# A change to a kernel

A Trainium2 kernel in raw Bass. Each change is traced through the code before it is run; then its result is given, and at the end why.

## The inputs

From the reference program:

~~~python
D_MODEL = 1024
BATCH = 1
SEQ = 512
DEPTH = 2
GRID_W = 64
CTX_LEN = 256
N_MIXERS = 2
NORM_EPS = 1e-6
DN_QK_HEADS = 8
DN_V_HEADS = 16
DN_HEAD_K = 128
DN_HEAD_V = 128
DN_KEY_DIM = DN_QK_HEADS * DN_HEAD_K
DN_VAL_DIM = DN_V_HEADS * DN_HEAD_V
DN_CONV_DIM = 2 * DN_KEY_DIM + DN_VAL_DIM
DN_CONV_K = 5
DN_CHUNK = 64
DN_IN_DIM = DN_CONV_DIM + DN_VAL_DIM + 4 * DN_V_HEADS
DT_MIN = 0.001
DT_MAX = 0.1
ATT_Q_HEADS = 8
ATT_KV_HEADS = 2
ATT_HEAD_DIM = 128
ATT_Q_DIM = ATT_Q_HEADS * ATT_HEAD_DIM
ATT_KV_DIM = ATT_KV_HEADS * ATT_HEAD_DIM
ATT_IN_DIM = ATT_Q_DIM + 2 * ATT_KV_DIM + ATT_Q_DIM
ATT_BLOCK = 128
ROPE_THETA = 10000.0
N_DN_LAYERS = (DEPTH + N_MIXERS - 1) // N_MIXERS
N_ATT_LAYERS = DEPTH // N_MIXERS
F32 = jnp.float32
DEPTH_2 = 1
N_MEM = 256
MAX_POS_OFFSET = 1024
BLOCK = 128
RMS_EPS = 1e-6
NEG_INF = -1e30
MLA_HEADS = 8
MLA_NOPE = 64
MLA_ROPE = 32
MLA_V = 64
MLA_QK_DIM = MLA_NOPE + MLA_ROPE
MLA_Q_RANK = 384
MLA_KV_RANK = 256
DIL_GROUPS = 3
def setup_inputs(seed=0):
    out = dict(first_inputs(seed))
    for name, value in second_inputs(seed + 1).items():
        if name != "x":
            out[name + "_2"] = value
    return out
def setup_inputs(seed=0):
    import zlib
    import numpy as np
    out = dict(_drawn_inputs(seed))
    spreads = {}
    factors = {'norm_g': 6.398,
     'dn_o_norm_g': 8.0,
     'att_q_norm_g': 8.0,
     'att_k_norm_g': 8.0,
     'mla_q_norm_2': 3.714,
     'g_mem_2': 3.301,
     'conv_b_2': 6.98}
    for name, (base, spread) in spreads.items():
        noise = np.random.default_rng([zlib.crc32(name.encode()), seed]).standard_normal(out[name].shape)
        drawn = base * np.exp(spread * noise) if base else spread * noise
        out[name] = __import__('jax').numpy.asarray(drawn.astype(out[name].dtype))
    for name, factor in factors.items():
        out[name] = (out[name] * factor).astype(out[name].dtype)
    return out
~~~

## The kernel

This version passes the check below. Parts that the changes do not touch are left out, as marked.

~~~python
import itertools
import math
from contextlib import ExitStack
import numpy as np
import concourse.bass as bass
from concourse import mybir
F32 = mybir.dt.float32
I32 = mybir.dt.int32
ALU = mybir.AluOpType
ACT = mybir.ActivationFunctionType
AX = mybir.AxisListType.X
MUL, ADD, SUB, MAX = ALU.mult, ALU.add, ALU.subtract, ALU.max
LN_SET = "natural_log_exp_and_others"
T_ALL, T_CTX, T_LAT = 768, 256, 512
T_PAD, HALF_PAD = 770, 385
EPS = 1e-6
STAGE = {word: stage for stage, words in {
    "mod": "mod sc mu0",
    "dn": "proj raw pads tap conv silu nrm turn v kn z pair osum osq ored orstd onrm fin y",
    "inv": "inv solve solved spread clean unit0 unit",
    "norms": "mu1 pre post ffn end",
    "qk": "qk qkn",
    "mla": "cq cqn ckv ckvn uq uk vm kr ang sin cos wkr0 km mla",
    "dil": "dil dil0 dil1 dil2 hp",
    "mem": "memq memk memv memn mem",
    "mix": "mix lse",
    "out": "gate branch merged wo",
}.items() for word in words.split()}
class Signals:
    def __init__(self, new_sem):
        self.new_sem, self.sems, self.counts, self.events = new_sem, {}, {}, {}
        self.engine, self.dry = None, True
    def of(self, engine):
        self.engine = engine
    def real(self):
        self.dry, self.counts = False, {}
    def count(self, event, sem, by):
        if sem not in self.sems:
            self.sems[sem] = self.new_sem(sem)
        self.counts[sem] = self.counts.get(sem, 0) + by
        if self.dry:
            assert event not in self.events, event
            self.events[event] = sem, self.counts[sem]
        assert self.events[event] == (sem, self.counts[sem]), event
        return self.sems[sem], by
    def mark(self, name, *which):
        return self.count((name, *which), self.engine + "_" + STAGE.get(name.split("_")[0], name.split("_")[0]), 1)
    def landed(self, name, *which):
        return self.count((name, *which), name, 16)
    def at(self, name, *which):
        if self.dry:
            return None, 0
        sem, value = self.events[(name, *which)]
        return self.sems[sem], value
class Issued:
    def then_inc(self, sem, by):
        return self
class Dry:
    def __init__(self):
        self.matmul = self.transpose = self.activation = self.tensor_tensor = self.issue
        self.tensor_scalar = self.scalar_tensor_tensor = self.tensor_copy = self.reciprocal = self.issue
        self.tensor_reduce = self.reduce_max = self.memset = self.dma_start = self.issue
        self.preload_act_table_set = self.issue
    def issue(self, *operands, **more):
        return Issued()
    def wait_ge(self, sem, value):
        pass
class Line:
    def __init__(self, e):
        self.e, self.met = e, {}
    def wait_ge(self, sem, value):
        if self.met.get(id(sem), 0) < value:
            self.met[id(sem)] = value
            self.e.wait_ge(sem, value)
class Tensor(Line):
    def __init__(self, e):
        super().__init__(e)
        self.matmul, self.transpose = e.matmul, e.transpose
class Vector(Line):
    def __init__(self, e):
        super().__init__(e)
        self.tensor_tensor, self.tensor_scalar, self.tensor_copy = e.tensor_tensor, e.tensor_scalar, e.tensor_copy
        self.scalar_tensor_tensor, self.reciprocal = e.scalar_tensor_tensor, e.reciprocal
        self.tensor_reduce, self.reduce_max, self.memset = e.tensor_reduce, e.reduce_max, e.memset
class Scalar(Line):
    def __init__(self, e):
        super().__init__(e)
        self.activation, self.dma_start = e.activation, e.dma_start
        self.preload_act_table_set = e.preload_act_table_set
class Pool(Line):
    def __init__(self, e):
        super().__init__(e)
        self.tensor_tensor, self.tensor_copy, self.memset = e.tensor_tensor, e.tensor_copy, e.memset
class Sync(Line):
    def __init__(self, e):
        super().__init__(e)
        self.dma_start = e.dma_start
def bc(ap, axis, shape):
    return ap.unsqueeze(axis).to_broadcast(shape)
# ... lines 100 to 106 stand in the diff
    a = np.zeros((128, NCONST), np.float32)
    i = np.arange(128)
    r, c = i[:, None], i[None, :]
    def put(name, value):
        a[:, slice(*CONST[name])] = value
    put("ident", np.eye(128))
    put("ones", 1.0)
    put("tri", np.concatenate([r <= c, r >= c], 1))
# ... lines 115 to 127 stand in the diff
        rot[64 + m, 80 + m] = 1.0
    put("perm96", rot)
    put("eps", EPS)
    put("lnq", math.log(128.0 ** -0.5))
    invf = np.zeros((128, 1), np.float32)
    f = np.float32(10000.0) ** (-np.arange(16, dtype=np.float32) / np.float32(16))
    invf[64:80, 0] = f
    invf[80:96, 0] = f
    put("invf", invf)
    return a
def join_table():
    r, eye = np.arange(128), np.tile(np.eye(64), (2, 1))
    return np.stack([np.concatenate([eye * ((r // b) % 2 == 1 - d)[:, None] for _ in range(4) for d in range(2)], 1)
                     for b in (16, 32)]).astype(np.float32)
def axial_tables():
    t = np.arange(512)
    row, col = (t // 64).astype(np.float32), (t % 64).astype(np.float32)
    inv = np.float32(10000.0) ** (-np.arange(0, 64, 2, dtype=np.float32) / np.float32(64))
# ... lines 146 to 152 stand in the diff
    r, c = i[:, None], i[None, :]
    slopes = np.exp2(-8.0 * np.arange(1, 13, dtype=np.float32) / 12).astype(np.float32)
    out = []
    def table(slope, dist, valid, dilation):
        out.append(np.where(valid, -slope * (dist * dilation).astype(np.float32), np.float32(NEG)))
    for h in range(4):
        table(slopes[3 * h], r + 128 - c, c >= r, 1)
        table(slopes[3 * h], r - c, r >= c, 1)
    for h in range(4):
        table(slopes[3 * h + 1], r - c, r >= c, 4)
    for h in range(4):
        table(slopes[3 * h + 2], r - c, (r >= c) & (r // 32 == c // 32), 16)
    out.append(np.zeros((128, 384)))
    out.append(np.where(r >= c, np.float32(0), np.float32(NEG)))
    return np.concatenate(out, 1).astype(np.float32)
VECS = {}
NVEC = 0
for _name, _w in [("ada_b", 48), ("norm_g", 16), ("conv", 160), ("cvec", 16), ("final_g", 8), ("qn_g", 1),
                  ("kn_g", 1), ("pre_mix", 8), ("b_gate", 24), ("mla_q", 3), ("mla_kv", 2), ("g_mem", 8),
                  ("post_mix", 8), ("pre_ffn", 8), ("conv_b", 44), ("conv_w", 132), ("post_ffn", 8), ("o_norm", 1)]:
    VECS[_name] = (NVEC, NVEC + _w)
    NVEC += _w
DN_OUT = [0, 1, 2, 3, 4, 5, 6, 7, 8, 9, 12, 13, 10, 11, 14, 15]
JOINS = [("p", 16), ("y", 16)] + [(what, 32) for what in ("x", "p", "y")] + [("x", 64), ("w", 64), ("y", 64)]
SEVEN = ("P1", "P2", "P6", "P5", "P7", "P3", "P4")
def dn_order():
    def project(j):
        return [("proj", j, n, part) for n in range(4) for part in range(4)]
    def conv(j, n, first=0, last=5):
        return [("conv", j, n, q) for q in range(first, last)]
    def unit(j, p, name):
        return [("pair", j, p, name, part) for part in range(2)]
    def norms(j, n):
        return [("norm_sq", j, n), ("norm", j, n), ("norm_x", j, n), ("turn", j, n)]
    def scaled(j, *chunks):
        return [(what, j, c) for c in chunks for what in ("qk", "at")]
    def masked(j):
        return [("pt", j, c) for c in (4, 2, 5, 0, 1, 3)]
    def grams(*chunks):
        return [x for c in chunks for x in (("spread", 0, c), ("exp", 0, c))]
    p = project(0)
    yield from p[:6]
    yield from conv(0, 0)
    yield from p[6:8]
    yield "ab", 0
    yield from conv(0, 1)
    yield from p[8:10]
    yield "ab", 1
    yield "silu", 0, 0, 1
    yield "norm_sq", 0, 0
    yield p[10]
    yield "ab", 2
    yield "norm", 0, 0
    yield p[11]
    yield "norm_x", 0, 0
    yield "norm_sq", 0, 1
    yield "ab", 3
    yield "ab", 4
    yield "norm", 0, 1
    yield p[12]
    yield "norm_x", 0, 1
    yield "kn", 0
    yield from grams(0, 1)
    yield p[13]
    z = unit(0, 2, "P1") + unit(0, 2, "P2")
    yield from (("gram", 0, 0), ("gram", 0, 1), *scaled(0, 0), p[14], *scaled(0, 1))
    yield from (*grams(4, 2), p[15])
    yield from (("gram", 0, 4), ("gram", 0, 2), *grams(3), *z[:1], *scaled(0, 4))
    yield from (*scaled(0, 2), ("gram", 0, 3), *z[1:3], *conv(0, 2, 0, 2), *scaled(0, 3), *grams(5), *conv(0, 2, 2, 3))
    yield from (*z[3:], ("gram", 0, 5), *scaled(0, 5), ("pair_add", 0, 2, "P2"), *conv(0, 2, 3), *unit(1, 0, "P1"), *conv(0, 3, 0, 2))
    for j in range(8):
        k = j + 1
        zh = [x for name in SEVEN for x in unit(j, 2, name)]
        def z_add(name):
            return [("pair_add", j, 2, name)]
        yield "clean", j
        if j < 7:
            yield from unit(k, 0, "P6") if j else unit(1, 0, "P2") + unit(1, 0, "P6")
            if j:
                yield "sum_o", j - 1
# ... lines 233 to 318 left out
        within, after, scale = ([[] for _ in range(6)] for _ in range(3))
# ... lines 320 to 376 left out
    at, live, free, pending = 0, [], list(range(lanes)), []
# ... lines 378 to 394 left out
        while pending and not any(row is x for x in live for row in pending[0][1]):
# ... lines 396 to 429 left out
def program(nc, D):
    ctx = ExitStack()
    with ctx:
        S = Signals(lambda name: ctx.enter_context(nc.semaphore(name)))
        at, mark, landed = S.at, S.mark, S.landed
        WORDS = 57232
        arena = ctx.enter_context(nc.sbuf_tensor("arena", [128, WORDS], F32))
        ps = ctx.enter_context(nc.psum_tensor("ps", [128, 8, 512], F32))
# ... lines 438 to 445 left out
        def K(name, a=0, b=None):
            lo, hi = CONST[name]
            return cst[:, lo + a:hi if b is None else lo + b]
# ... lines 449 to 451 left out
        ident, ones, eps = K("ident"), K("ones"), K("eps")
# ... lines 453 to 504 left out
        ada1, acc1 = ([arena[:, at_Yf + a:at_Yf + a + n] for a in where] for n, where in (
# ... lines 506 to 516 left out
        qT4, zT = take(8 * 512), take(8 * 512)
        kT2, vN2, ax = take(2 * T_ALL), take(6 * 256), take(1024)
        mark_n = top[0]
        sqb1, rsb = take(T_ALL), take(T_ALL)
# ... lines 521 to 536 left out
        posi, pos, ang, rn, rr2 = (take(512) for _ in range(5))
# ... lines 538 to 722 left out
        def partners(size, d):
            a = (size // 32) * 64 + d * 32
            return bc(K("join", a, a + 32).rearrange("p (b t) -> p b t", t=size), 1, [128, 4, 32 // size, size])
# ... lines 726 to 738 left out
        perm96 = cst[0:96, CONST["perm96"][0]:CONST["perm96"][1]]
# ... lines 740 to 970 left out
        def tensor_program(e):
            S.of("pe")
            emptied = {b: None for b in range(8)}
            def take_banks(*banks):
                for b in banks:
                    if emptied[b]:
                        e.wait_ge(*at(*emptied[b]))
            def leave_banks(event, *banks):
                for b in banks:
                    emptied[b] = event
# ... lines 981 to 1063 left out
            def ab(step):
# ... lines 1065 to 1076 left out
                elif step == 2:
                    e.wait_ge(*at("ab_g"))
                    take_banks(4, 5)
                    for d in range(2):
                        e.matmul(ps[:, 5, d * 96:d * 96 + 96].rearrange("p (c h) -> p c h", c=6),
                                 K("tri", d * 128, d * 128 + 128), gv[:, d], start=True, stop=True)
                        e.matmul(ps[:, 5, 192 + d * 96:192 + d * 96 + 96].rearrange("p (c h) -> p c h", c=6),
                                 K("strict", d * 128, d * 128 + 128), gv[:, d], start=True, stop=True)
# ... lines 1085 to 1277 left out
                    e.wait_ge(*at("scan_vn", j, s, d))
                    e.wait_ge(*at("inv_dve", j, c, "PT"))
                    for h in range(2):
                        a = place(c, d, h)
                        m = e.matmul(ps[:, 2, d * 256 + h * 128:d * 256 + h * 128 + 128], PT[:, a:a + 128],
                                     un(vn, 2 * d + h), start=True, stop=True)
                m.then_inc(*mark("scan_o_pe", j, s))
                leave_banks(("scan_o", j, s), 2)
            def finish(j):
                e.wait_ge(*at("onrm", j))
                take_banks(4, 5, 6)
                for h in range(2):
                    for c in range(6):
                        n = h * 6 + c
                        m = e.transpose(ps[:, 4 + n // 4, (n % 4) * 128:(n % 4) * 128 + 128],
                                        oF[:, c * 256 + h * 128:c * 256 + h * 128 + 128], ident)
                m.then_inc(*mark("fin_pe", j))
                leave_banks(("y", j), 4, 5, 6)
            def dn_out(n, k, parts):
                lhsT = slab("dn_out", n // 2)[:, (2 * k + n % 2) * 128:(2 * k + n % 2) * 128 + 128]
                e.wait_ge(*here("dn_out", n // 2))
                if k < 12:
                    first = max(0, k // 2 - 2) and k // 2
                    e.wait_ge(*at(f"in_y{first}", int(first == 4)))
                else:
                    e.wait_ge(*at("y", k // 2))
                for part in parts:
                    b = OUT[n % 3][part]
                    if k == 0:
                        take_banks(b)
                    o, x = (ps[:, b, 0:256], Y_CTX[k]) if part else (ps[:, b, :], Y_LAT[k])
                    m = e.matmul(o, lhsT, x, start=k == 0, stop=k == 15)
                if k == 15:
                    m.then_inc(*mark("dn_out_pe", n))
                    leave_banks(("dn_out_ev", n), *OUT[n % 3])
            for what, *which in dn_order():
                if what == "proj":
                    proj(*which)
                elif what == "out":
                    dn_out(*which)
                elif what == "ab":
                    ab(*which)
                elif what == "mod_k":
                    mod_k(*which)
                elif what == "mod_turn":
                    mod_turn(*which)
                elif what == "norm":
                    norm(*which)
                elif what == "turn":
                    turn(*which)
                elif what == "kn":
                    kn(*which)
                elif what == "pair":
                    pair_product(*which)
                elif what == "gram":
                    gram(*which)
                elif what == "x":
                    halves_x(*which[1:]) if which[0] == 64 else join_x(*which[1:])
                elif what == "p":
                    join_p(*which)
                elif what == "w":
                    halves_w(*which[1:])
                elif what == "y":
                    halves_y(*which[1:]) if which[0] == 64 else join_y(*which)
                elif what == "scan_s":
                    scan_s(*which)
                elif what == "scan_v":
                    scan_v(*which)
                elif what == "scan_u":
                    scan_u(*which)
                elif what == "scan_o":
                    scan_o(*which)
                elif what == "finish":
                    finish(*which)
            for n in range(2, 8):
                for k in range(16):
                    dn_out(n, k, (0, 1))
                for slab_ in ((), (), (0, 1), (2,), (3,), (4,), (5,), ())[n]:
                    mod_sums(1, slab_, 7 if slab_ < 4 else 6, acc1[slab_ % 2])
            leave_banks(("mod_m", 1, 0), 7)
# ... lines 1358 to 1370 stand in the diff
                    m = e.matmul(ps[:, 4, :], ones, sqn[t % 2][:, 0:512], start=True, stop=True)
                    if t >= 8:
                        m = e.matmul(ps[:, 5, 0:256], ones, sqn[t % 2][:, 512:768], start=True, stop=True)
                    m.then_inc(*mark("qkn_ms", t))
                    leave_banks(("qkn_ln", t), 4, 5)
            def modulated(k):
                e.wait_ge(*at("mu1_u", k))
                return lat(k)
            for n in range(8):
                e.wait_ge(*here("att_q", n // 4))
                take_banks(n % 4)
                product("att_q", n, slab("att_q", n // 4), 4, n % 4, 8, modulated, n % 4)
                heads_norm(n - 1)
            wv = slab("att_kv", 0).rearrange("p (k m) -> p k m", k=8)
            e.wait_ge(*here("att_kv", 0))
            for n in range(2):
                take_banks(2 * n, 2 * n + 1)
                for k in range(8):
                    w = wv[:, k, n * 128:n * 128 + 128]
                    e.matmul(ps[:, 2 * n, :], w, lat(k), start=k == 0, stop=k == 7)
                    m = e.matmul(ps[:, 2 * n + 1, 0:256], w, uT1[:, k * T_ALL:k * T_ALL + 256], start=k == 0, stop=k == 7)
                m.then_inc(*mark("att_k_pe", n))
                leave_banks(("att_k_ev", n), 2 * n, 2 * n + 1)
                heads_norm(7 + n)
            for c in range(6):
                take_banks(c % 4)
                for k in range(8):
                    m = e.matmul(ps[:, c % 4, 0:256], uT1[:, k * T_ALL + c * 128:k * T_ALL + c * 128 + 128],
                                 wv[:, k, 256:512], start=k == 0, stop=k == 7)
                m.then_inc(*mark("att_v_pe", c))
                leave_banks(("att_v_ev", c), c % 4)
                heads_norm(9 + c)
            def rows(tag, what, lane, h, q, P, width, b, scores):
                wide_ = (b, b + 1) if width > 512 else (b,)
                if what == "scores":
                    take_banks(*wide_)
                    scores(b).then_inc(*mark(f"{tag}_s", h, q))
                    leave_banks((f"{tag}_exp", h, q), *wide_)
                if what == "turn_p":
                    take_banks(*wide_)
                    e.wait_ge(*at(f"{tag}_p", h, q))
                    for c in range(width // 128):
                        m = e.transpose(psf[:, b * 512 + c * 128:b * 512 + c * 128 + 128], P[:, c * 128:c * 128 + 128], ident)
                    m.then_inc(*mark(f"{tag}_t", h, q))
                    leave_banks((f"{tag}_pt", h, q), *wide_)
            e.wait_ge(*at("qk_x", 9))
            e.wait_ge(*at("att_v_ev", 5))
            for what, *which in gqa_order():
                if what == "att_z":
                    n, part = which
                    w = slab("att_z", n // 4)
                    if part == 0:
                        e.wait_ge(*here("att_z", n // 4))
                        take_banks(7)
                    for k in range(2 * part, 2 * part + 2):
                        m = e.matmul(ps[:, 7, :], w[:, (k * 4 + n % 4) * 128:(k * 4 + n % 4) * 128 + 128], lat(k),
                                     start=k == 0, stop=k == 7)
                    if part == 3:
                        m.then_inc(*mark("att_z_pe", n))
                        leave_banks(("att_z_ev", n), 7)
                elif what == "pv":
                    h, = which
                    b, P = 6, PT_att[h % 2].rearrange("p (c q) -> p c q", c=6)
                    for q in range(4):
                        e.wait_ge(*at("att_pt", h, q))
                    take_banks(b)
                    for c in range(6):
                        m = e.matmul(ps[:, b, :], vN2[:, c * 256 + (h // 4) * 128:c * 256 + (h // 4) * 128 + 128],
                                     P[:, c, :], start=c == 0, stop=c == 5)
                    m.then_inc(*mark("att_pv", h))
                    leave_banks(("att_y", h), b)
                elif what in ("scores", "weights", "turn_p"):
                    lane, h, q = which
                    def scores(b):
                        x = qT4[:, h * 512 + q * 128:h * 512 + q * 128 + 128]
                        a = (h // 4) * T_ALL
                        e.matmul(ps[:, b, :], x, kT2[:, a:a + 512], start=True, stop=True)
                        return e.matmul(ps[:, b + 1, 0:256], x, kT2[:, a + 512:a + 768], start=True, stop=True)
                    rows("att", what, lane, h, q, P_att[lane], T_ALL, 2 * lane, scores)
            e.wait_ge(*at("att_y", 7))
# ... lines 1451 to 1485 left out
            e.matmul(ps[0:96, 5, :], perm96, kr[0:96], start=True, stop=True).then_inc(*mark("kr_rot"))
# ... lines 1487 to 1489 left out
            for h in range(8):
# ... lines 1491 to 1499 left out
                e.matmul(ps[0:96, 5 + h % 2, :], perm96, qm[0:96, h * 512:(h + 1) * 512], start=True, stop=True).then_inc(
# ... lines 1501 to 1762 left out
        def scalar_program(e):
# ... lines 1764 to 1768 left out
            def mean_square(tag, n, width, b, squares, src, rstd, div, ready, free=None):
# ... lines 1770 to 1777 left out
                e.activation(rstd[:, 0:width], psf[:, b * 512:b * 512 + width], ACT.Ln, bias=eps, scale=1.0 / div).then_inc(
# ... lines 1779 to 1785 left out
            def root(tag, width, b, rstd):
                e.wait_ge(*at(f"{tag}_ms"))
                e.activation(rstd, psf[:, b * 512:b * 512 + width], ACT.Ln, bias=eps, scale=1.0 / 1024.0).then_inc(
# ... lines 1789 to 1801 left out
            e.activation(rstd0, psf[:, 1536:1536 + T_PAD], ACT.Ln, bias=eps, scale=1.0 / 1024.0).then_inc(*mark("mu0_r", 0))
# ... lines 1803 to 1814 left out
            def ab(step):
# ... lines 1816 to 1822 left out
                elif step == 1:
# ... lines 1824 to 1828 left out
                    e.activation(tm2, tm2, ACT.Ln, bias=K("ones", 0, 1), scale=1.0).then_inc(*mark("ab_sp", 2))
# ... lines 1830 to 1882 left out
            def norm(j, n):
# ... lines 1884 to 1889 left out
                e.activation(rsA, psf[:, b * 512:b * 512 + T_ALL], ACT.Ln, bias=eps).then_inc(*mark("nrm_ln", j, n))
                e.wait_ge(*at("nrm_ln", j, n))
                if n == 0:
                    m = e.activation(rsA, rsA, ACT.Exp, scale=-0.5, bias=K("lnq"))
# ... lines 1894 to 1978 left out
            def sum_sq(j):
                e.wait_ge(*at("ored", j))
                e.activation(o_ms, o_ms, ACT.Ln, bias=eps, scale=1.0 / 128).then_inc(*mark("orstd", j, 0))
# ... lines 1982 to 2049 left out
            e.dma_start(ax, D["axial"]).then_inc(*landed("in_ax"))
            def heads_norm(t):
# ... lines 2052 to 2055 left out
                if t:
                    e.wait_ge(*at("qkn_x", t - 1))
                e.activation(rsb[:, 0:width], psf[:, 2048:2048 + width], ACT.Ln, bias=eps, scale=1.0 / 128.0).then_inc(
# ... lines 2059 to 2065 left out
            for n in range(8):
                x = qT4[:, n * 512:(n + 1) * 512]
# ... lines 2068 to 2072 left out
            for n in range(2):
                x = kT2[:, n * T_ALL:(n + 1) * T_ALL]
# ... lines 2075 to 2123 left out
            e.activation(r1sq, ps[:, 4, :], ACT.Ln, bias=eps, scale=1.0 / 1024.0).then_inc(*mark("fin_r", 0))
# ... lines 2125 to 2129 left out
            e.activation(r2, r2, ACT.Ln, bias=eps, scale=1.0 / 1024.0).then_inc(*mark("pre_r", 0))
# ... lines 2131 to 2134 left out
            e.activation(sinT[P96], rr2[P96], ACT.Sin).then_inc(*mark("sin"))
            e.wait_ge(*at("ang_c"))
            e.activation(cosT[P96], ang[P96], ACT.Sin).then_inc(*mark("cos"))
            e.preload_act_table_set(LN_SET)
            e.wait_ge(*at("cos"))
# ... lines 2140 to 2307 left out
        def vector_program(e):
# ... lines 2309 to 2427 left out
            def qk(j, c):
                e.wait_ge(*at("inv_act", j, c, "KB"))
                e.tensor_tensor(qk_of(c), bc(ps[:, gram_bank(j, c), 128:256], 1, [128, 2, 128]),
                                K("tri").rearrange("p (d s) -> p d s", d=2), MUL).then_inc(*mark("inv_dve", j, c, "QK"))
# ... lines 2432 to 2524 left out
                if j < 6:
                    o = oF.rearrange("p (h n) -> p h n", h=2)
                    o1, o2 = o[:, :, 256:768], o[:, :, 0:256]
                else:
                    o1, o2 = g[:, :, 258:770], g[:, :, 0:256]
                e.wait_ge(*at("z_silu", j))
                e.wait_ge(*at("fin_pe", j))
                e.scalar_tensor_tensor(o1, t[:, :, 256:768], V("o_norm"), g[:, :, 258:770], MUL, MUL)
                e.scalar_tensor_tensor(o2, t[:, :, 0:256], V("o_norm"), g[:, :, 0:256], MUL, MUL).then_inc(*mark("y", j))
            for what, *which in dn_order():
                if what == "conv":
                    conv(*which)
                elif what == "ab":
                    ab(*which)
                elif what == "mod_turn" and which == [5]:
                    e.wait_ge(*at("mod_tr", 5))
                    mod_add(0, True, 7)
                elif what == "norm_sq":
                    norm_sq(*which)
                elif what == "norm_x":
                    norm_x(*which)
                elif what == "turn":
                    turn(*which)
                elif what == "qk":
                    qk(*which)
                elif what == "at":
                    at_(*which)
                elif what == "pt":
                    pt(*which)
                elif what == "solve":
                    solve(*which)
                elif what == "x" and which[0] == 32:
                    join_x(*which[1:])
                elif what == "x" and which[0] == 64:
                    halves_x(*which[1:])
                elif what == "p":
                    join_p(*which)
                elif what == "scan_s":
                    scan_s(*which)
                elif what == "scan_v":
                    if which[1] < 5:
                        scan_v(*which)
                elif what == "scan_u":
                    scan_u(*which)
                elif what == "scan_o":
                    scan_o(*which)
                elif what == "sum_o":
                    sum_o(*which)
                elif what == "sum_sq":
                    sum_sq(*which)
                elif what == "gate_o":
                    gate_o(*which)
                elif what == "fin_y":
                    fin_y(*which)
                elif what == "pair_add":
                    pair_add(*which)
            def slab_sums(n):
                e.wait_ge(*at(f"in_ada{n % 3}", 2 + n // 3))
                if n >= 2:
                    e.wait_ge(*at("mod_sum", 1, n - 2))
                for k in range(8):
                    mod_acc(1, n, k, ada1[n % 3], acc1[n % 2])
            e.wait_ge(*at("fin_pe", 7))
            slab_sums(0)
            e.wait_ge(*at("in_h", 1))
            for n in range(8):
                o, (b, b2) = hT[:, n * T_ALL:(n + 1) * T_ALL], OUT[n % 3]
                if n >= 2:
                    add_square("mu1", n - 1, total1, squares1)
                e.wait_ge(*at("dn_out_pe", n))
                e.wait_ge(*at("mod_m", 0, 1))
                e.scalar_tensor_tensor(o[:, 256:768], ps[:, b, :], modv(0, 16 + n, 0), o[:, 256:768], MUL, ADD)
                e.scalar_tensor_tensor(o[:, 0:256], ps[:, b2, 0:256], modv(0, 16 + n, 1), o[:, 0:256], MUL, ADD).then_inc(
                    *mark("dn_out_ev", n))
                if 1 <= n <= 5:
                    slab_sums(n)
                if n == 5:
                    e.wait_ge(*at("mod_sum", 1, 3))
                    mod_add(1, False, 7)
            e.wait_ge(*at("mod_sum", 1, 5))
# ... lines 2605 to 2617 stand in the diff
                if t:
                    r = t - 1
                    rotate(r, qT4[:, r * 512:(r + 1) * 512] if r < 8 else kT2[:, (r - 8) * T_ALL + 256:(r - 7) * T_ALL])
                if t < 10:
                    x, g = (qT4[:, t * 512:(t + 1) * 512], V("qn_g")) if t < 8 else (
                        kT2[:, (t - 8) * T_ALL:(t - 7) * T_ALL], V("kn_g"))
                    e.wait_ge(*at("qkn_r", t))
                    e.scalar_tensor_tensor(x, x, g, rsb[:, 0:512 if t < 8 else T_ALL], MUL, MUL).then_inc(*mark("qkn_x", t))
            def rows(tag, what, lane, h, q, P, small, width, b, es, bias=None, den=None, nm=None):
                sm, P, x = small[:, lane * 8:lane * 8 + 8], P[:, 0:width], psf[:, b * 512:b * 512 + width]
                nm, den = sm[:, 1:2] if nm is None else nm, sm[:, 2:3] if den is None else den
                if what == "scores":
                    e.wait_ge(*at(f"{tag}_s", h, q))
                    if bias is not None:
                        e.scalar_tensor_tensor(P, x, es, bias, MUL, ADD).then_inc(*mark(f"{tag}_b", h, q))
                        e.wait_ge(*at(f"{tag}_b", h, q))
                        x, es = P, 1.0
                    e.reduce_max(sm[:, 0:1], x, AX).then_inc(*mark(f"{tag}_mx", h, q))
                    e.wait_ge(*at(f"{tag}_mx", h, q))
                    e.tensor_scalar(nm, sm[:, 0:1], -es, None, MUL).then_inc(*mark(f"{tag}_nm", h, q))
                if what == "weights":
                    e.wait_ge(*at(f"{tag}_exp", h, q))
                    e.reciprocal(sm[:, 3:4], den).then_inc(*mark(f"{tag}_rd", h, q))
                    e.wait_ge(*at(f"{tag}_rd", h, q))
                    e.tensor_scalar(P, P, sm[:, 3:4], None, MUL).then_inc(*mark(f"{tag}_p", h, q))
            for what, *which in gqa_order():
                if what == "pv":
                    h, = which
                    e.wait_ge(*at("att_pv", h))
                    if h < 7:
                        e.tensor_copy(qT4[:, h * 512:(h + 1) * 512], ps[:, 6, :]).then_inc(*mark("att_y", h))
                    else:
                        x = zT[:, h * 512:(h + 1) * 512]
                        e.wait_ge(*at("att_silu", 1))
                        e.tensor_tensor(x, ps[:, 6, :], x, MUL).then_inc(*mark("att_y", h))
                elif what == "att_gate":
                    h, = which
                    x = zT[:, h * 512:(h + 1) * 512]
                    e.wait_ge(*at("att_silu", h // 4))
                    e.wait_ge(*at("att_y", h))
                    e.tensor_tensor(x, qT4[:, h * 512:(h + 1) * 512], x, MUL).then_inc(*mark("att_gate", h))
                elif what in ("scores", "weights", "turn_p"):
                    lane, h, q = which
                    rows("att", what, lane, h, q, P_att[lane], small_att, T_ALL, 2 * lane, 128.0 ** -0.5)
            for n in range(8):
                o = hT[:, n * T_ALL + 256:(n + 1) * T_ALL]
                e.wait_ge(*at("att_out_pe", n))
                e.scalar_tensor_tensor(o, ps[:, n % 4, :], modv(1, 16 + n, 0), o, MUL, ADD).then_inc(*mark("att_out_ev", n))
                if n == 0:
                    e.tensor_tensor(gp, V("final_g"), V("pre_mix"), MUL).then_inc(*mark("gp"))
                if n >= 2:
                    for v, total in enumerate((sumA, sumB)):
                        e.wait_ge(*at("fin_sq", n - 1, v))
                        if n > 2:
                            e.wait_ge(*at("fin_add", n - 2, v))
                        e.tensor_tensor(total, total, squares2[(n - 1) % 2][v], ADD).then_inc(*mark("fin_add", n - 1, v))
            def normed(tag, n, out, x, g):
                e.wait_ge(*at(f"{tag}_r", 1))
                for k in range(n):
                    e.scalar_tensor_tensor(out[:, k * 512:(k + 1) * 512], x(k), g[:, k:k + 1], r5, MUL, MUL).then_inc(
                        *mark(f"{tag}_x", k))
            e.wait_ge(*at("fin_ms", 1))
            e.wait_ge(*at("fin_r", 2))
            e.tensor_tensor(r2, ps[:, 5, :], r1sq, MUL).then_inc(*mark("fin_t"))
            e.wait_ge(*at("pre_r", 1))
            e.tensor_tensor(r12, r2, r5, MUL).then_inc(*mark("fin_r12"))
            e.wait_ge(*at("fin_r12"))
            e.wait_ge(*at("gp"))
            for to, x_tag, gain, root in ((hn, "pre_x", gp, r12), (X, "fin_x", V("final_g"), r5)):
                if to is X:
                    e.wait_ge(*at("pre_x", 7))
                for k in range(8):
                    e.scalar_tensor_tensor(to[:, k * 512:(k + 1) * 512], hT[:, k * T_ALL + 256:(k + 1) * T_ALL],
                                           gain[:, k:k + 1], root, MUL, MUL).then_inc(*mark(x_tag, k))
            TWO_PI = 2.0 * math.pi
            MAGIC = 12582912.0
            C1 = 6.28125
            C2 = float((np.array(TWO_PI - C1, np.float32).view(np.int32) & np.int32(-4096)).view(np.float32))
            C3 = TWO_PI - C1 - C2
            PI = 3.1415925
            e.wait_ge(*at("in_pos"))
            e.tensor_copy(pos[P96], posi[P96].bitcast(I32)).then_inc(*mark("ang", 0))
            e.wait_ge(*at("ang", 0))
            e.tensor_scalar(ang[P96], pos[P96], cst[0:96, CONST["invf"][0]:CONST["invf"][1]], None, MUL).then_inc(
                *mark("ang", 1))
            e.wait_ge(*at("ang", 1))
            e.tensor_scalar(rn[P96], ang[P96], 1.0 / TWO_PI, None, MUL).then_inc(*mark("ang", 2))
            e.wait_ge(*at("ang", 2))
            e.tensor_scalar(rn[P96], rn[P96], MAGIC, None, ADD).then_inc(*mark("ang", 3))
            e.wait_ge(*at("ang", 3))
            e.tensor_scalar(rn[P96], rn[P96], -MAGIC, None, ADD).then_inc(*mark("ang", 4))
            for i, c in enumerate((C1, C2, C3)):
                e.wait_ge(*at("ang", 4 + i))
                e.scalar_tensor_tensor(ang[P96], rn[P96], -c, ang[P96], MUL, ADD).then_inc(*mark("ang", 5 + i))
            e.wait_ge(*at("ang", 7))
            e.tensor_scalar(rr2[P96], ang[P96], PI, -PI, ALU.min, MAX).then_inc(*mark("ang_s"))
            e.wait_ge(*at("ang_s"))
            e.tensor_scalar(ang[P96], ang[P96], math.pi / 2, None, ADD).then_inc(*mark("ang", 8))
            e.wait_ge(*at("ang", 8))
            e.tensor_scalar(rn[P96], ang[P96], math.pi, -TWO_PI, ALU.is_gt, MUL).then_inc(*mark("ang", 9))
            e.wait_ge(*at("ang", 9))
            e.tensor_tensor(ang[P96], ang[P96], rn[P96], ADD).then_inc(*mark("ang", 10))
            e.wait_ge(*at("ang", 10))
            e.tensor_scalar(ang[P96], ang[P96], PI, -PI, ALU.min, MAX).then_inc(*mark("ang_c"))
# ... lines 2722 to 2729 left out
            e.wait_ge(*at("cos"))
# ... lines 2731 to 2981 left out
        def pool_program(e):
# ... lines 2983 to 3033 left out
            e.wait_ge(*at("cos"))
# ... lines 3035 to 3122 left out
def layout(a):
# ... lines 3124 to 3131 left out
    groups = [np.concatenate([x[:, j * n:(j + 1) * n] for x, n in ((q, 128), (k, 128), (v, 256))], 1)
              for j in range(8)]
    D["w_dn"] = np.concatenate([_tiles(g, 512) for g in groups])
# ... lines 3135 to 3140 left out
    vecs = {
        "ada_b": np.concatenate([_cols(a["ada_b"][i]) for i in range(2)], 1),
        "norm_g": np.concatenate([_cols(a["norm_g"][i]) for i in range(2)], 1),
# ... lines 3144 to 3152 left out
    D["vecs"] = np.concatenate([vecs[n] for n in VECS], 1)
    assert D["vecs"].shape == (128, NVEC)
    D["ada_w"] = np.concatenate([_tiles(a["ada_w"][i], 512) for i in range(2)])
    D["xT"] = _feat(np.concatenate([a["ctx"][0], np.zeros((2, a["x"].shape[2]), np.float32), a["x"][0]], 0))
# ... lines 3157 to 3175 left out
    D["w_br"] = np.stack([np.concatenate(_tiles(a[n][0], 512), 1) for n in ("w_br_mla_2", "w_br_dil_2", "w_br_mem_2")])
    D["w_o"] = _tiles(a["w_o_2"][0], 512)
    up = a["w_ffn_up_2"][0]
    D["w_up"] = _tiles(np.concatenate([up[:, s + 256 * n:s + 256 * n + 256] for n in range(11)
# ... lines 3180 to 3199 left out
~~~

## The check

Each version is built for the chip and then run in the instruction-level simulator with its race detector on. The run must end, and the outputs must be finite and agree with the reference within bounds. A version can fail by a data race, a semaphore race, a deadlock, NaN or inf, wrong values, a read of memory that it has not written, or a refusal by the build. The simulator fills memory that was never written with NaN and refuses most reads of bytes that still belong to an earlier tile.

## Change 1, to the kernel above

~~~diff
--- before.py
+++ after.py
@@ -100,7 +100,7 @@
 CONST = {}
 NCONST = 0
 for _name, _w in [("ident", 128), ("ones", 128), ("tri", 256), ("strict", 256), ("join", 128),
-                  ("perm", 128), ("perm96", 96), ("eps", 1), ("lnq", 1), ("invf", 1)]:
+                  ("perm96", 96), ("eps", 1), ("lnq", 1), ("invf", 1)]:
     CONST[_name] = (NCONST, NCONST + _w)
     NCONST += _w
 def constants():
@@ -115,13 +115,6 @@
     put("strict", np.concatenate([r > c, r < c], 1))
     x = np.arange(32)[None, :]
     put("join", np.concatenate([r % 64 // b == 2 * (x // b) + 1 - d for b in (16, 32) for d in range(2)], 1))
-    rot = np.zeros((128, 128), np.float32)
-    for m in range(128):
-        if m % 64 < 32:
-            rot[m + 32, m] = -1.0
-        else:
-            rot[m - 32, m] = 1.0
-    put("perm", rot)
     rot = np.zeros((128, 96), np.float32)
     for m in range(16):
         rot[80 + m, 64 + m] = -1.0
@@ -146,7 +139,8 @@
     ang = np.zeros((128, 512), np.float32)
     for m in range(128):
         ang[m] = (row if m < 64 else col) * inv[m % 32]
-    return np.concatenate([np.cos(ang), np.sin(ang)], 1).astype(np.float32)
+    sign = np.where(np.arange(128) % 64 < 32, np.float32(1), np.float32(-1))[:, None]
+    return np.concatenate([np.cos(ang), sign * np.sin(ang)], 1).astype(np.float32)
 NEG = -1e30
 def bias_tables():
     i = np.arange(128)
@@ -1358,13 +1352,6 @@
             leave_banks(("mod_m", 1, 1), 6)
             sum_squares("mu1", total1, squares1[1], 4)
             def heads_norm(t):
-                if 0 <= t - 1 < 10:
-                    r = t - 1
-                    x = qT4[:, r * 512:(r + 1) * 512] if r < 8 else kT2[:, (r - 8) * T_ALL + 256:(r - 7) * T_ALL]
-                    e.wait_ge(*at("qkn_x", r))
-                    take_banks(6)
-                    e.matmul(ps[:, 6, :], K("perm"), x, start=True, stop=True).then_inc(*mark("qk_rot", r))
-                    leave_banks(("qk_sin", r), 6)
                 if 0 <= t < 10:
                     e.wait_ge(*at("qkn_sq", t))
                     take_banks(4, 5)
@@ -2605,13 +2592,15 @@
             mod_add(1, True, 6)
             normalise("mu1", hT, uT1, rstd1)
             def rotate(t, x):
-                e.wait_ge(*at("qk_rot", t))
+                e.wait_ge(*at("qkn_x", t))
                 e.wait_ge(*at("in_ax"))
                 if t:
                     e.wait_ge(*at("qk_x", t - 1))
-                e.tensor_tensor(sqb1[:, 0:512], ps[:, 6, :], ax[:, 512:1024], MUL).then_inc(*mark("qk_sin", t))
+                for a in (0, 32, 64, 96):
+                    m = e.tensor_tensor(sqb1[a ^ 32:(a ^ 32) + 32, 0:512], x[a:a + 32], ax[a:a + 32, 512:1024], MUL)
+                m.then_inc(*mark("qk_sin", t))
+                e.wait_ge(*at("qk_sin", t))
                 e.tensor_tensor(x, x, ax[:, 0:512], MUL).then_inc(*mark("qk_cos", t))
-                e.wait_ge(*at("qk_sin", t))
                 e.wait_ge(*at("qk_cos", t))
                 e.tensor_tensor(x, x, sqb1[:, 0:512], ADD).then_inc(*mark("qk_x", t))
             for t in range(11):
~~~

### Trace

1. The diff, in order.
   - `CONST`: the 128-column entry "perm" goes. Entries after it ("perm96", "eps", "lnq", "invf") move down 128 columns, and `NCONST` drops by 128.
   - `constants()`: the 128×128 `rot` table and `put("perm", rot)` go.
   - `axial_tables()`: the sine half is multiplied by a per-partition sign, +1 where m % 64 < 32 and -1 elsewhere. Shape stays [128, 1024].
   - PE `heads_norm`: the wait on `qkn_x`, `take_banks(6)`, the matmul marked `qk_rot` and `leave_banks(("qk_sin", r), 6)` go.
   - Vector `rotate`: one [128, 512] product from PSUM bank 6 becomes four [32, 512] products, SBUF to SBUF, into `sqb1` in the other 32-partition block. The wait on `qk_rot` becomes one on `qkn_x`, and the wait on `qk_sin` moves ahead of the cosine product.

2. Constants. Could a column number go stale? `K(name)` reads `lo, hi = CONST[name]`, and `perm96 = cst[0:96, CONST["perm96"][0]:CONST["perm96"][1]]` also goes by name. `put` uses `slice(*CONST[name])` on an array of `NCONST` columns. After the edit "join" is still at 768..896 and "perm96" is 896..992, "eps" 992, "lnq" 993, "invf" 994, `NCONST` 995. The second `rot = np.zeros((128, 96), ...)` is still created before `rot[80 + m, 64 + m]` is written, so the deleted array is not needed. The arena shrinks rather than grows. The lines that place `cst` and the overlays are left out.

3. The arithmetic, old form. The matmul gives out[m] = sum over k of perm[k, m]·x[k]. `rot[m + 32, m] = -1.0` for m % 64 < 32 gives -x[m+32], and the other case gives x[m-32]. The vector then multiplied by sin[m].
   New form, a = 0: source partitions 0..31, destination 32..63, since 0 ^ 32 = 32. Partition 5 carries sign +1, so `sqb1[37] = x[5]·sin[5]`. The old value was x[5]·sin[37].
   `ang[m] = (row if m < 64 else col) * inv[m % 32]` gives the same angle at 5 and 37, both using `row` and inv[5].
   a = 32: destination 0..31, sign -1, so sqb1[5] = -x[37]·sin[37], and the old value is -x[37]·sin[5], equal.
   a = 64: destination 96..127, both on `col`, sign +1 because 64 % 64 = 0. a = 96: destination 64..95, sign -1. All four blocks agree, and the destinations 32, 0, 96, 64 cover all 128 partitions once. The cosine half carries no sign. Is the signed sine read elsewhere? The printed readers of `ax` are in `rotate` only; other lines are left out.

4. Operand legality of `tensor_tensor(sqb1[a ^ 32:(a ^ 32) + 32, 0:512], x[a:a + 32], ax[a:a + 32, 512:1024], MUL)`. All three are fp32 [32, 512]. The two inputs start in the same quadrant, which is what the Trainium skill's VectorE page asks of two SBUF inputs. `is_A` there needs inputs in different quadrants, so no hang pair forms.
   May the output start in another quadrant than the inputs? That page's held model judges `X.out.start_quadrant` and the inputs' quadrants separately, with `W` and `R` kept apart, and its hang and refusal conditions compare inputs only. A change of output quadrant merely holds the instruction. Each block is exactly one 32-partition quadrant, starting at 0, 32, 64 or 96. For t = 8, x is `kT2[:, 256:768]`, 512 columns; for t = 9 it is `kT2[:, 1024:1536]`. Shapes match.

5. Order within `rotate`, first trip. The outer loop at t = 0 waits on `qkn_r` 0 and issues the in-place scale marked `qkn_x` 0. At t = 1 it calls `rotate(0, qT4[:, 0:512])`: waits on `qkn_x` 0, then `in_ax`, then reads x. That covers the same-engine read-after-write.
   The four products are in flight with only the last incrementing. Does `qk_sin` cover the first three? The Trainium skill's PSUM page says the ScalarE/VectorE/GpSimdE queues are strict FIFO, and the increment sits on the last engine instruction, firing on its completion. The wait on `qk_sin` then stands before `x = x·cos`, so the overwrite of x follows all four reads. This is needed because block a = 0 of x is still an operand, and it closes there.
   The add waits on `qk_cos`, and both of its inputs are complete.

6. `sqb1` reuse. At t = 4 the wait `qk_x` 3 precedes the four writes, so the previous add has finished reading `sqb1`. Last trip: outer t = 10 calls `rotate(9, ...)`, waiting on `qkn_x` 9 and `qk_x` 8.
   First trip: could an earlier PE reader of those bytes be unordered now that `qk_rot` 0 is gone? `qkn_x` 0 follows `qkn_r` 0, whose chain begins with the PE's `qkn_ms` 0, issued in `heads_norm(0)` at n = 1, after the last `dn_out`, the `mu1` sums and products 0 and 1. MATMULs start and complete in program order, so older PE reads are finished. Product 0 also waited on each `mu1_u`. The old wait added only product 2 to that.

7. Waits lost on PE. The removed `e.wait_ge(*at("qkn_x", r))` guarded only the removed read of x. Banks 4 and 5 are still guarded by `take_banks(4, 5)` through `qkn_ln`. Score matmuls wait on `e.wait_ge(*at("qk_x", 9))`, so qT4 and kT2 are final before use.
   Bank 6: previously its last event was `qk_sin` 9. Now `leave_banks(("mod_m", 1, 1), 6)` stays current until "pv" calls `take_banks(b)` with b = 6. That wait names the vector's read, `mod_add(1, True, 6)`, which precedes all rotations. No stale event remains.

8. Calls of `heads_norm`: n - 1 gives -1..6, 7 + n gives 7 and 8, 9 + c gives 9..14. With `if 0 <= t < 10` each of 0..9 runs once; the former t = 10 call now does nothing. The first `qkn_ms` count on PE's "qk" semaphore shifts, but `events` is rebuilt in the dry run.
   Does any wait keep the name `qk_rot`? Both printed uses are removed. An unseen one cannot be judged.

9. Semaphore counts on the vector "qk" semaphore. Per rotation there are still three marks, `qk_sin`, `qk_cos`, `qk_x`, in the same order, plus one `qkn_x`. Only one of the four products increments. The moved wait asks for a value already scheduled ahead of it in the same queue, and the next value needs it first, so no different increment meets it.

10. Deadlock. `rotate(0)` now needs only the vector's own `qkn_x` 0 and the DMA `in_ax`. Scalar waits `qkn_x` t - 1 before reusing `rsb`, and that is issued before `rotate(t - 1)`. PE waits less than before. No cycle arises.

11. Weighing. No fault was followed to a failure. The riskiest new access is the cross-quadrant write to `sqb1` beside the in-place cosine write of x. The first is confined to single quadrants with matching inputs, and the second is closed by `e.wait_ge(*at("qk_sin", t))` now standing before it. The sign folding reproduces the old rotation block by block. The forecast is a pass, with remaining doubt in left-out uses of "perm" or the signed table.

Verdict before the run: it passes the check (chance of passing: 91 in 100).

### Result

The version passed the check. It also gave the right result on a Trainium2 chip.

## Why change 1 passed

A near version failed with a data race:

~~~text
RaceCondition: Single-core race (core 0)
WRITE(arena) without proper synchronization with prior op READ(arena) which is DVE instruction #1529, but this WRITE is only synchronized with DVE instructions through #1528.
Prior Instruction I-13011 : DVE TensorTensor wait:S[in_ax]>=16 out=[dt.float32@arena_set+1869923:[[57232, 32], [1, 512]]] in=[dt.float32@arena_set+26211:[[57232, 32], [1, 512]], dt.float32@arena_set+37987:[[57232, 32], [1, 512]]] op=AluOpType.mult 
[cut]
~~~

From that version to this one:

~~~diff
--- before.py
+++ after.py
@@ -2600,6 +2600,6 @@
                     m = e.tensor_tensor(sqb1[a ^ 32:(a ^ 32) + 32, 0:512], x[a:a + 32], ax[a:a + 32, 512:1024], MUL)
                 m.then_inc(*mark("qk_sin", t))
+                e.wait_ge(*at("qk_sin", t))
                 e.tensor_tensor(x, x, ax[:, 0:512], MUL).then_inc(*mark("qk_cos", t))
-                e.wait_ge(*at("qk_sin", t))
                 e.wait_ge(*at("qk_cos", t))
                 e.tensor_tensor(x, x, sqb1[:, 0:512], ADD).then_inc(*mark("qk_x", t))
~~~

The weakest place was the in-place cosine product. The four sine products read `x[a:a + 32]` from SBUF, and `e.tensor_tensor(x, x, ax[:, 0:512], MUL)` overwrites that x. What keeps it right is `e.wait_ge(*at("qk_sin", t))` standing before the overwrite.

The near version had that wait after the cosine product. Its message names as prior reader a DVE multiply, I-13011, with `S[in_ax]>=16` and 32-partition operands. Its output starts at 1869923 = 32 × 57232 + 38499, so it writes partition 32 and reads partition 0: the a = 0 block of the first rotation. The unsynchronised WRITE is cut off. The cosine product is the next writer of x, and the two versions differ only in whether the wait on `qk_sin` stands before it, so it is that write.

The rule is the message's: a VectorE write needs proper synchronization with an earlier VectorE read of a part of the bytes it writes, here a wait or an explicit drain covering it, even on one engine. The Trainium skill's PSUM page calls the VectorE queue strict FIFO, but its VectorE page warns of same-engine read-after-write without a semaphore; it does not settle this write-after-read.

Before the change, the only read of x in the rotation ahead of the cosine product was the PE matmul's, and the wait on `qk_rot` preceded the cosine product. The old sine product read bank 6. Whether the near version goes wrong on a chip: not run.

The trace in hindsight. Step 5 decided it: the moved wait puts all four reads of x before the overwrite.

Step 8 is false in "The first `qkn_ms` count on PE's "qk" semaphore shifts". `heads_norm(0)` issued no `qk_rot`; the first one stood in `heads_norm(1)`, ahead of `qkn_ms` 1. So the counts drop from `qkn_ms` 1 on, and `qkn_ms` 0 keeps its value. The conclusion stands, as events are recounted.

Step 2 is false in "The arena shrinks rather than grows": the diff leaves `WORDS = 57232` alone, and the near version's message still shows a row of 57232. Only the constants, `NCONST`, shrink by 128 columns.

Steps 6 and 7 lean partly on left-out bodies: `product`, the scalar `heads_norm`, and where `mod_add` marks `mod_m`. The result settles the doubts about an unseen use of "perm" or `qk_rot`, and about another reader of the signed sine. The chip run also supports the cross-quadrant output of step 4.

To carry over. When a matmul's read of a tile is replaced by same-engine reads of it in SBUF, check that a wait on the last of those reads stands before the tile is overwritten in place, not merely before the result is used.
